# A change to a kernel

A Trainium2 kernel in Tile. Each change is traced through the code before it is run; then its result is given, and at the end why.

## The inputs

From the reference program:

~~~python
D_MODEL = 1024
BATCH = 1
SEQ = 1024
DEPTH = 1
DEC_BATCH = 8
DEC_SEQ = 1
PAST_LEN = 4096
PAGE_SIZE = 128
D_MIX = D_MODEL
W_A = D_MIX // 2
W_B = D_MIX - W_A
DH_A = 64
E_A = 2 * DH_A
H_A = W_A // E_A
G_B = 4
C_B = W_B // G_B
CHUNK = 128
H_M = 4
DH_M = D_MODEL // H_M
N_MEM = 256
D_FF = ((8 * D_MODEL // 3 + 127) // 128) * 128
NB = 32
MAX_DIST = 128
BLOCK_Q = 128
MIX_IN = 3 * W_A + 2 * W_B
LN_EPS = 1e-5
NEG_INF = -1e30
ALPHA = (2 * DEPTH) ** 0.25
BETA = (8 * DEPTH) ** -0.25
kernel_name = 'hymba_diffattn_sgu_macaron_deepnorm_step'
~~~

The reference program's inputs, by name, type and shape:

~~~text
x_prompt: float32 [1, 1024, 1024]
x_sample: float32 [8, 1, 1024]
mem_prompt: float32 [1, 256, 1024]
cache_k: float32 [1, 320, 128, 4, 128]
cache_v: float32 [1, 320, 128, 4, 128]
cache_mem_k: float32 [1, 8, 256, 4, 256]
cache_mem_v: float32 [1, 8, 256, 4, 256]
page_table: int32 [8, 32]
rel_bias: float32 [32, 4]
ln_g: float32 [1, 4, 1024]
ln_b: float32 [1, 4, 1024]
ffn1_w_in: float32 [1, 1024, 5632]
ffn1_w_out: float32 [1, 2816, 1024]
w_mix_in: float32 [1, 1024, 2560]
w_mix_out: float32 [1, 1024, 1024]
lambda_q1: float32 [1, 64]
lambda_k1: float32 [1, 64]
lambda_q2: float32 [1, 64]
lambda_k2: float32 [1, 64]
subln_g: float32 [1, 128]
sgu_ln_g: float32 [1, 512]
sgu_ln_b: float32 [1, 512]
sgu_w: float32 [1, 4, 128, 128]
sgu_b: float32 [1, 4, 128]
xq_w: float32 [1, 1024, 1024]
xkv_w: float32 [1, 1024, 2048]
xo_w: float32 [1, 1024, 1024]
ffn2_w_in: float32 [1, 1024, 5632]
ffn2_w_out: float32 [1, 2816, 1024]
~~~

## The kernel

This version passes the check below. Parts that the changes do not touch are left out, as marked.

~~~python
import math
from contextlib import ExitStack
import concourse.bass as bass
import concourse.tile as tile
from concourse import mybir
from concourse.masks import make_identity
F32 = mybir.dt.float32
F32R = mybir.dt.float32r
I32 = mybir.dt.int32
AF = mybir.ActivationFunctionType
ALU = mybir.AluOpType
AX = mybir.AxisListType
P = 128
D = 1024
KT = 8
SEQ = 1024
# ... lines 17 to 22 stand in the diff
AHEAD = 2
FREE = object()
ALPHA = 2.0 ** 0.25
EPS = 1e-5
NEG = -1e30
class Trunk:
# ... lines 29 to 33 left out
        self.dec, self.dstage, self.credit, self.anchor, self.pe_last = None, 0, 0.0, None, None
        self.rate = [2.6, 1.0, 0.0, 0.0]
        self.cst = self.pool("cst", 1)
        self.wp = self.pool("wp", 1)
        self.slots()
        self.dram = self.pool("scr", 1, space=bass.MemoryType.DRAM)
# ... lines 40 to 42 left out
    def pool(self, name, bufs, ctx=None, **kw):
        return (ctx or self.ctx).enter_context(self.tc.tile_pool(name=name, bufs=bufs, **kw))
    def mm_bank(self, name="mm"):
        return self.psA.tile([P, 512], F32, tag="mm", name=name)
    def dx_bank(self, name="dx"):
        return self.psB.tile([P, 512], F32, tag="dx", name=name)
    def dec_bank(self):
        return self.psD.tile([P, 512], F32, tag="dec", name="dec")
    def split(self, hi, lo, src):
        self.nc.scalar.copy(hi, src)
        self.nc.vector.tensor_tensor(lo, src, hi.bitcast(F32), op=ALU.subtract)
    def spawn(self, gen):
        self.bg.append(gen)
        return gen
    def chain(self, prev, gen):
        def run():
            while prev in self.bg and prev not in self.free:
                yield
            for x in gen:
                if x is FREE:
                    self.free.append(me)
                yield
        me = run()
        return self.spawn(me)
    def tick(self, n=1):
        for _ in range(n):
# ... lines 69 to 77 left out
        for _ in range(n):
# ... lines 79 to 92 left out
    def drain(self, *gens):
        for g in gens or list(self.bg):
            for _ in g:
                pass
            if g in self.bg:
                self.bg.remove(g)
    def unit(self, src, kt=KT):
        nc = self.nc
        raw = self.raw()
        pool, bufs = self.wpools[self.wnext % len(self.wpools)]
        self.wnext += 1
        wh = pool.tile([P, D], F32R, tag="wh", bufs=bufs, name="wh")
        wl = pool.tile([P, D], F32R, tag="wl", bufs=bufs, name="wl")
        dst = raw.rearrange("p (k c) -> p k c", k=kt) if kt > 1 else raw
# ... lines 107 to 109 left out
    def slots(self, extra=None, n=0):
        self.wpools = [(self.wp, NW)] * NW + [(extra, n)] * n
        self.wnext = 0
    def col_unit(self, w, c0):
        return self.unit(w[:, c0:c0 + P].rearrange("(k p) c -> p k c", p=P))
    def row_unit(self, w, r0):
        return self.unit(w[r0:r0 + P, :], kt=1)
    def proj(self, ps, w, xh, xl, first=0):
        mm = self.nc.tensor.matmul
        wh, wl = w
        for i in range(KT):
            k = (first + i) % KT
            ks = slice(k * P, (k + 1) * P)
            mm(ps, wh[:, ks], xh[:, k], start=(i == 0), stop=False)
            mm(ps, wh[:, ks], xl[:, k], start=False, stop=False)
            self.pe_last = mm(ps, wl[:, ks], xh[:, k], start=False, stop=(i == KT - 1))
            if i % 4 == 3:
                self.beat(12 * xh.shape[2])
    def constants(self):
        nc, cst = self.nc, self.cst
        self.ident = cst.tile([P, P], F32, name="ident")
# ... lines 131 to 137 left out
        self.gsub = cst.tile([P, 1], F32, name="gsub")
        self.neglam = cst.tile([P, 1], F32, name="neglam")
        self.lncol = cst.tile([P, 64], F32, name="lncol")
    def raw(self):
        return self.wp.tile([P, D], F32, tag="raw", bufs=2, name="raw")
# ... lines 143 to 145 left out
        rows = t[:64, :P]
        nc.sync.dma_start(rows[0:32], a["ln_g"].rearrange("o l (k p) -> (o l k) p", p=P))
        nc.sync.dma_start(rows[32:64], a["ln_b"].rearrange("o l (k p) -> (o l k) p", p=P))
        ps = self.dx_bank()
        nc.tensor.transpose(ps[:, :64], rows, self.ident[:64, :64])
        nc.sync.dma_start(self.gsub, a["subln_g"].rearrange("o p -> p o"))
        nc.vector.tensor_scalar(self.gsub, self.gsub, 0.8, None, op0=ALU.mult)
# ... lines 153 to 171 left out
        ps = self.dx_bank()
# ... lines 173 to 184 left out
    def rstd(self, out, var, eps, pool, scale=1.0):
        nc = self.nc
        n, w = out.shape
        ve = pool.tile([P, w], F32, tag="ve", bufs=2, name="ve")[:n]
        t = pool.tile([P, w], F32, tag="vt", bufs=2, name="vt")[:n]
        nc.vector.tensor_scalar(ve, var, scale, eps, op0=ALU.mult, op1=ALU.add)
        nc.vector.tensor_scalar(out.bitcast(I32), ve.bitcast(I32), -0.5, float(0x5F3759DF), op0=ALU.mult, op1=ALU.add)
        s = 1.0
        for _ in range(3):
            if w == 1:
                nc.vector.scalar_tensor_tensor(t, out, ve, out, op0=ALU.mult, op1=ALU.mult)
            else:
                nc.vector.tensor_tensor(t, out, out, op=ALU.mult)
                nc.vector.tensor_tensor(t, t, ve, op=ALU.mult)
            nc.vector.scalar_tensor_tensor(out, t, -3.0 * s * s, out, op0=ALU.add, op1=ALU.mult)
            s = -2.0 * s * s * s
        nc.vector.tensor_scalar(out, out, 1.0 / s, None, op0=ALU.mult)
    def layer_norm(self, y, l, eps, pool, hi, lo, post=None, nsub=2):
# ... lines 203 to 216 left out
        for s, t1 in zip(subs, t1s):
# ... lines 218 to 220 left out
            nc.vector.tensor_tensor(ys, ys, ps.unsqueeze(1).to_broadcast([P, KT, w]), op=ALU.subtract)
            t2 = pool.tile([P, 4, w], F32, tag="t2", bufs=1, name="t2")
            nc.scalar.activation(t1, ys[:, 0:4], AF.Square)
            nc.scalar.activation(t2, ys[:, 4:8], AF.Square)
            nc.vector.tensor_tensor(t1, t1, t2, op=ALU.add)
# ... lines 226 to 239 stand in the diff
        for i, t0 in enumerate(cols):
            u = 2 * P - t0 if i == 2 else 0
            nc.tensor.matmul(ps[:, t0 + u:t0 + P], self.ones, dg[:, i, u:], start=True, stop=True)
        rb = ps.unsqueeze(1).to_broadcast([P, 4, n])
        for k0 in (0, 4):
            ks = slice(k0, k0 + 4)
# ... lines 246 to 259 left out
        for step in range(2):
# ... lines 261 to 275 left out
        for cols, op in ((slice(l * KT, l * KT + KT), ALU.mult), (slice(32 + l * KT, 32 + l * KT + KT), ALU.add)):
# ... lines 277 to 288 left out
        mm = nc.tensor.matmul
# ... lines 290 to 294 left out
        xs = a["x_sample"].rearrange("i o c -> (i o) c")
# ... lines 296 to 299 left out
        ps = self.dec_bank()
# ... lines 301 to 304 left out
        w_in, w_out = a["ffn1_w_in"][0], a["ffn1_w_out"][0]
# ... lines 306 to 325 left out
        ps = self.dec_bank()
# ... lines 327 to 336 left out
        ps = self.dec_bank()
        for hh in range(2):
# ... lines 339 to 341 left out
        for hh in range(2):
# ... lines 343 to 347 left out
        R = dk.tile([P, 5, P], F32, name="R")
# ... lines 349 to 369 left out
        pt = dk.tile([P, ND], I32, name="pt")
        src = a["page_table"]
# ... lines 372 to 376 left out
        nc.vector.tensor_scalar(pt, pt, 6, None, op0=ALU.logical_shift_left)
# ... lines 378 to 415 left out
        ps = self.dec_bank()
# ... lines 417 to 422 left out
        ps = self.dec_bank()[:, :64]
# ... lines 424 to 430 left out
        ps = self.dec_bank()[:, :64]
        mm(ps, self.ones, m, start=True, stop=True)
# ... lines 433 to 451 left out
        st = dk.tile([ND, 6], F32, name="dst")
        mv = dk.tile([ND, 2], F32, name="dmv")
# ... lines 454 to 467 left out
        ps = self.dec_bank()
# ... lines 469 to 472 left out
    def dec_out(self, src, k0, pool):
        nc = self.nc
        oh = pool.tile([P, 4, ND], F32R, tag="doh", bufs=1, name="doh")
# ... lines 476 to 482 stand in the diff
        q = nc.gpsimd
        pages = a["cache_v"].rearrange("o g (a b) h e -> (o g a) (b h e)", b=2)
        vo = dv.tile([P, 512], F32, name="vo")
        for s in range(ND):
            if s % 4 == 0:
                ps = self.dec_bank()
            cs = slice((s % 4) * P, (s % 4 + 1) * P)
            vn = dv.tile([1, 512], F32, tag="vnew", bufs=1, name="vnew")
            q.dma_start(vn, self.rows[2, s:s + 1, :])
            for rr in range(16):
                st = self.dec_stage()
# ... lines 494 to 520 left out
        ps = self.dec_bank()
# ... lines 522 to 533 left out
    def ffn(self, w_in, w_out, XH, XL, A, sl, groups, gp, ready, after, order=CHUNKS, before=None, rows=None):
# ... lines 535 to 537 left out
        def hidden(wab, c, G, f):
            s = sl[c]
            n = s.stop - s.start
            pa = self.mm_bank()[:, :n]
            self.proj(pa, wab[0], XH[c][:, :, s], XL[c][:, :, s])
            pb = self.mm_bank()[:, :n]
            self.proj(pb, wab[1], XH[c][:, :, s], XL[c][:, :, s])
            g = gp.tile([P, CH], F32, tag="g", bufs=2, name="g")[:, :n]
            nc.scalar.activation(g, pa, AF.Silu)
            self.anchor = nc.vector.tensor_tensor(g, g, pb, op=ALU.mult)
            gh = gp.tile([P, CH], F32R, tag="gh", name="gh")[:, :n]
            gl = gp.tile([P, CH], F32R, tag="gl", name="gl")[:, :n]
            self.split(gh, gl, g)
            G[f, c] = (gh, gl)
            self.tick()
            self.tick()
# ... lines 554 to 576 left out
        for gi, gn in enumerate(groups):
            fs = list(range(f0, f0 + gn))
            f0 += gn
            G = {}
# ... lines 581 to 632 left out
    def bcast(self, dst, src):
        self.nc.sync.dma_start(dst, src.to_broadcast(list(dst.shape)))
# ... lines 635 to 646 left out
        ps = self.mm_bank()
# ... lines 648 to 654 left out
    def proj_group(self, units, XH, XL, sl, evac, ready=None, after=None, order=CHUNKS, first=0):
# ... lines 656 to 666 left out
    def sgu_tile(self, j, sp):
# ... lines 668 to 672 left out
        ps = self.mm_bank()
        for g in range(4):
            nc.tensor.transpose(ps[:, g * P:(g + 1) * P], v[:, g], self.ident)
        st = sp.tile([P, 6], F32, tag="st", bufs=2, name="st")
        mv = sp.tile([P, 2], F32, tag="mv", bufs=2, name="mv")
# ... lines 678 to 687 left out
        ps = self.mm_bank()
        for g in range(4):
            gs = slice(g * P, (g + 1) * P)
            nc.tensor.matmul(ps[:, gs], vn[:, gs], self.sgw[:, gs], start=True, stop=True)
        o = sp.tile([P, 512], F32, tag="sgx", bufs=2, name="sgo")
        nc.vector.tensor_tensor(o, ps, self.sB, op=ALU.add)
        ov = o.rearrange("p (g t) -> p g t", g=4)
        nc.vector.tensor_tensor(ov, ov, u, op=ALU.mult)
        oh = sp.tile([P, 512], F32R, tag="oh", bufs=1, name="oh")
# ... lines 697 to 703 stand in the diff
        return [self.col_unit(w, 1536 + g * P) for g in range(g0, g1)]
    def gate_evac(self, pool, g0, sl, tok, then=None):
        def evac(i, c, ps):
            n = sl[c].stop - sl[c].start
            u = pool.tile([P, CH], F32, tag="gu", bufs=2, name="gu")[:, :n]
# ... lines 709 to 717 left out
    def mix_in(self, XH, XL, sl, tok):
        nc, a = self.nc, self.a
        w = a["w_mix_in"][0]
        kp = self.pool("kqv", 1, self.c2, reuse_waits="tile")
        cs = ExitStack()
        sp = self.pool("sgu", 1, cs, reuse_waits="tile")
        done, tiles = [0], [self.spawn(self.sgu_constants(sp))]
# ... lines 725 to 751 left out
        for h in range(4):
# ... lines 753 to 756 left out
            for kind, c0 in kinds:
# ... lines 758 to 768 left out
                if h == 1 and kind == "v":
                    self.drain(*tiles)
                    cs.close()
                    self.mp = self.pool("mem", 1, self.cm, side="right", reuse_waits="tile")
                    self.memkv = self.mem_kv(self.mp)
                    self.fill(4)
        self.drain()
# ... lines 776 to 779 left out
        self.mv = [self.dram.tile([2, P, D], F32, name="mv" + x) for x in "hl"]
# ... lines 781 to 824 left out
    def attention(self, aq, at):
        nc = self.nc
        mm = nc.tensor.matmul
# ... lines 828 to 903 left out
        def out(h, i, o, ms):
            r = at.tile([P, 4], F32, tag="ro", bufs=2, name="ro")
            self.rstd(r, ms, EPS, at, 1.0 / P)
            nc.vector.tensor_tensor(o, o, r.unsqueeze(2).to_broadcast([P, 4, P]), op=ALU.mult)
            for _ in range(8 if h < 3 or i < 4 else 4):
                yield
# ... lines 910 to 930 stand in the diff
        for x in range(n + 4):
            if x < n:
                h, i = steps[x]
                S[x] = scores(T[h], h, i)
# ... lines 935 to 943 stand in the diff
            self.tick()
            self.beat(4096)
# ... lines 946 to 951 left out
            if 0 <= x - 3 < n:
# ... lines 953 to 956 left out
                values(T[h], i, W.pop(x - 3), S.pop(x - 3)[1], o, ms)
                if i % 4 == 3:
                    self.spawn(out(h, i, o, ms))
            self.tick()
# ... lines 961 to 1006 stand in the diff
                with self.tc.issue_after(self.last_load.ins):
                    load_o(c)
# ... lines 1009 to 1044 stand in the diff
        cd.close()
        return ready, order
    def kv_unit(self, h):
        pool, bufs = self.wpools[self.wnext % len(self.wpools)]
        self.wnext += 1
        t = []
        for tag, src in (("wh", [m[2 * h:2 * h + 2].rearrange("k p m -> p k m") for m in self.mk]),
                         ("wl", [m[:, :, h * 256:(h + 1) * 256].rearrange("t p e -> p t e") for m in self.mv])):
# ... lines 1053 to 1058 left out
    def cross_attend(self, xp, kvs, order):
        nc = self.nc
        mm = nc.tensor.matmul
        XH, XL = self.XH, self.XL
        def scores(h, c, t0, n):
            kv = kvs[h]
            ps = self.mm_bank("xs")[:n, :256]
            ts = slice(t0, t0 + n)
            for kt in range(2):
                qh, ql = XH[c][:, 2 * h + kt, ts], XL[c][:, 2 * h + kt, ts]
                mm(ps, qh, kv[0][:, kt], start=(kt == 0), stop=False)
                mm(ps, qh, kv[1][:, kt], start=False, stop=False)
                mm(ps, ql, kv[0][:, kt], start=False, stop=(kt == 1))
            mx = xp.tile([P, 1], F32, tag="xm", bufs=6, name="xm")[:n]
            sm = xp.tile([P, 1], F32, tag="xsum", bufs=6, name="xsum")[:n]
            p = xp.tile([P, 256], F32, tag="xp", bufs=6, name="xp")[:n]
# ... lines 1075 to 1097 stand in the diff
                for t in range(2):
                    mm(ps, kv[2][:, t, es], pt[0][:, t, s], start=(t == 0), stop=False)
                    mm(ps, kv[2][:, t, es], pt[1][:, t, s], start=False, stop=False)
                    mm(ps, kv[3][:, t, es], pt[0][:, t, s], start=False, stop=(t == 1))
                self.split(XH[c][:, 2 * h + e, s], XL[c][:, 2 * h + e, s], ps)
        steps = [(h, c) for h in range(4) for c in order]
        n = len(steps)
        S, W = {}, {}
# ... lines 1106 to 1113 stand in the diff
            if 0 <= x - 2:
                values(*steps[x - 2], W.pop(x - 2))
    def decode_cross(self, xp, qd, oh, ol):
        nc, a = self.nc, self.a
        mm = nc.tensor.matmul
        q = nc.gpsimd
        rows = self.dram.tile([2, ND, D], F32, name="xrows")
        rt = xp.tile([ND, D], F32, tag="drow", bufs=1, name="drow")
        for hh in range(2):
# ... lines 1123 to 1129 left out
        def stage(name, s, r):
            st = xp.tile([P, D], F32, tag="xst", bufs=3, name="xst")
# ... lines 1132 to 1147 left out
        ps = self.dec_bank()
# ... lines 1149 to 1154 left out
        ps = self.dec_bank()[:, :32]
# ... lines 1156 to 1161 left out
        ps = self.dec_bank()[:, :32]
        mm(ps, self.ones, m, start=True, stop=True)
# ... lines 1164 to 1167 left out
        for s in range(ND):
            if s % 2 == 0:
                ps = self.dec_bank()
            cs = slice((s % 2) * 256, (s % 2 + 1) * 256)
            for r in range(2):
                st = stage("cache_mem_v", s, r)
# ... lines 1174 to 1183 left out
        rt = xp.tile([ND, D], F32, tag="drow", bufs=1, name="drow")
        q.dma_start(rt, rows[1])
        yield
# ... lines 1187 to 1245 stand in the diff
        self.x1s = self.dram.tile([KT, P, SEQ], F32, name="x1s")
        self.OHs = self.dram.tile([KT, P, SEQ + ND], F32, name="OHs")
        self.OLs = self.dram.tile([KT, P, SEQ + ND], F32, name="OLs")
        self.scr = {x: self.dram.tile([4, P, SEQ], F32, name="scr_" + x) for x in ("qh", "ql", "kh", "kl", "v")}
        self.rows = self.dram.tile([5, ND, 512], F32, name="rows")
        self.us = self.dram.tile([8, P, SEQ], F32, name="us")
        self.dvo = self.dram.tile([ND, 4, P], F32, name="dvo")
        self.x1d = self.cst.tile([P, KT, ND], F32, name="x1d")
# ... lines 1254 to 1257 left out
        FS = {c: slice(0, CH) for c in CHUNKS}
# ... lines 1259 to 1261 left out
        if self.stop == "dec":
            self.dec = self.decode()
            self.dec_until(2)
            self.dv2 = self.pool("dv2", 1, cd, side="right", reuse_waits="tile")
# ... lines 1266 to 1271 left out
        self.dec = self.decode()
        with ExitStack() as cx:
# ... lines 1274 to 1278 left out
            with ExitStack() as c1:
# ... lines 1280 to 1308 left out
                norm = {}
                lnp = []
                def before():
                    self.dec_until(2)
                    self.dv2 = self.pool("dv2", 1, cd, side="right", reuse_waits="tile")
                    lnp.append(self.pool("lnp", 1, c1, side="right", reuse_waits="tile"))
                def after(c):
                    s = PS[c]
                    n = s.stop - s.start
                    def post():
                        nc.sync.dma_start(self.x1s[:, :, TOK[c]:TOK[c] + n].rearrange("k p t -> p k t"), A[c][:, :, s])
                    norm[c] = self.chain(norm.get(c - 1), self.layer_norm(
                        A[c][:, :, s], 0, 4 * EPS, lnp[0], XH[c][:, :, s], XL[c][:, :, s], post))
                    self.drain(norm[c])
                self.ffn(a["ffn1_w_in"][0], a["ffn1_w_out"][0], XH, XL, A, PS, [2] * 11, gp, load, after, before=before)
                cg.close()
                up = self.pool("ux", 1, c1, reuse_waits="tile")
# ... lines 1326 to 1334 stand in the diff
            self.rate[2] = 0.0
            self.attention(aq, at)
            self.drain()
            self.fill(64)
# ... lines 1339 to 1377 stand in the diff
    msk = np.zeros((4, 384), np.float32)
    for i in range(384):
# ... lines 1380 to 1410 left out
~~~

## The check

Each version is built for the chip and then run in the instruction-level simulator with its race detector on. The run must end, and the outputs must be finite and agree with the reference within bounds. A version can fail by a data race, a semaphore race, a deadlock, NaN or inf, wrong values, a read of memory that it has not written, or a refusal by the build. The simulator fills memory that was never written with NaN and refuses most reads of bytes that still belong to an earlier tile. Tile gives a tile its slot at its first write; tiles of one tag take their slots in the order in which the code first writes them, while other ready work may be reordered; a deadlock over slots is found when the kernel is built.

## Change 1, to the kernel above

~~~diff
--- before.py
+++ after.py
@@ -17,6 +17,8 @@
 ND = 8
 CH = 344
 CHUNKS = (0, 1, 2)
+CE = 264
+WE = {0: 264, 1: 256, 2: 256, 3: 256}
 D_FF = 2816
 NF = D_FF // P
 NW = 5
@@ -226,14 +228,14 @@
             nc.vector.tensor_tensor(t1[:, 0:2], t1[:, 0:2], t1[:, 2:4], op=ALU.add)
             nc.vector.tensor_tensor(s2[:, s], t1[:, 0], t1[:, 1], op=ALU.add)
         yield
-        cols = [0, P, n - P]
+        cols = [0, P, n - P][:2 if n == 2 * P else 3]
         ps = self.dx_bank()
         for i, t0 in enumerate(cols):
             nc.tensor.matmul(ps[:, i:i + 1], s2[:, t0:t0 + P], self.ones_d[:, 0:1], start=True, stop=True)
-        r = pool.tile([P, 3], F32, tag="rs", bufs=1, name="rs")
-        self.rstd(r, ps[:, :3], eps, pool)
+        r = pool.tile([P, 3], F32, tag="rs", bufs=1, name="rs")[:, :len(cols)]
+        self.rstd(r, ps[:, :len(cols)], eps, pool)
         dg = pool.tile([P, 3, P], F32, tag="dg", bufs=1, name="dg")
-        for i in range(3):
+        for i in range(len(cols)):
             nc.vector.tensor_scalar(dg[:, i], self.ident, r[:, i:i + 1], None, op0=ALU.mult)
         yield FREE
         ps = self.dx_bank()[:, :n]
@@ -476,7 +478,7 @@
         ol = pool.tile([P, 4, ND], F32R, tag="dol", bufs=1, name="dol")
         self.split(oh, ol, src)
         for dst, x in ((self.OHs, oh), (self.OLs, ol)):
-            nc.gpsimd.dma_start(dst[k0:k0 + 4, :, :ND].rearrange("g p i -> p g i"), x.bitcast(F32))
+            nc.gpsimd.dma_start(dst[k0:k0 + 4, :, SEQ:].rearrange("g p i -> p g i"), x.bitcast(F32))
     def decode_values(self):
         nc, a, dv = self.nc, self.a, self.dv2
         mm = nc.tensor.matmul
@@ -697,7 +699,7 @@
         ol = sp.tile([P, 512], F32R, tag="ol", bufs=1, name="ol")
         self.split(oh, ol, o)
         for dst, src in ((self.OHs, oh), (self.OLs, ol)):
-            nc.sync.dma_start(dst[4:8, :, ND + j * P:ND + (j + 1) * P].rearrange("g p t -> p g t"),
+            nc.sync.dma_start(dst[4:8, :, j * P:(j + 1) * P].rearrange("g p t -> p g t"),
                               src.bitcast(F32).rearrange("p (g t) -> p g t", g=4))
     def gate_units(self, g0, g1):
         w = self.a["w_mix_in"][0]
@@ -910,21 +912,19 @@
             ps = self.dx_bank()
             for k in range(4):
                 nc.tensor.transpose(ps[:, k * P:(k + 1) * P], o[:, k], self.ident)
-            t0 = ND + (i - 3) * P
-            u, v = max(t0, CH), min(t0 + 512, 2 * CH)
-            src = ps[:, u - t0:v - t0]
-            hi = self.XH[1][:, h, u - CH:v - CH]
-            nc.scalar.mul(hi, src, self.gsub)
-            nc.vector.scalar_tensor_tensor(self.XL[1][:, h, u - CH:v - CH], src, self.gsub, hi.bitcast(F32),
-                                           op0=ALU.mult, op1=ALU.subtract)
-            u, v = (t0, u) if u > t0 else (v, t0 + 512)
-            src = ps[:, u - t0:v - t0]
-            oh = at.tile([P, CH], F32R, tag="oh", bufs=1, name="oh")[:, :v - u]
-            ol = at.tile([P, CH], F32R, tag="ol", bufs=1, name="ol")[:, :v - u]
-            nc.scalar.mul(oh, src, self.gsub)
-            nc.vector.scalar_tensor_tensor(ol, src, self.gsub, oh.bitcast(F32), op0=ALU.mult, op1=ALU.subtract)
-            nc.sync.dma_start(self.OHs[h, :, u:v], oh.bitcast(F32))
-            nc.sync.dma_start(self.OLs[h, :, u:v], ol.bitcast(F32))
+            t0 = (i - 3) * P
+            if t0 == 0:
+                hi = self.XH[1][:, h, :256]
+                nc.scalar.mul(hi, ps[:, 256:], self.gsub)
+                nc.vector.scalar_tensor_tensor(self.XL[1][:, h, :256], ps[:, 256:], self.gsub, hi.bitcast(F32),
+                                               op0=ALU.mult, op1=ALU.subtract)
+            n = 256 if t0 == 0 else 512
+            oh = at.tile([P, 512], F32R, tag="oh", bufs=1, name="oh")[:, :n]
+            ol = at.tile([P, 512], F32R, tag="ol", bufs=1, name="ol")[:, :n]
+            nc.scalar.mul(oh, ps[:, :n], self.gsub)
+            nc.vector.scalar_tensor_tensor(ol, ps[:, :n], self.gsub, oh.bitcast(F32), op0=ALU.mult, op1=ALU.subtract)
+            nc.sync.dma_start(self.OHs[h, :, t0:t0 + n], oh.bitcast(F32))
+            nc.sync.dma_start(self.OLs[h, :, t0:t0 + n], ol.bitcast(F32))
         steps = [(h, i) for h in range(4) for i in range(8)]
         n = len(steps)
         T, S, W = {0: load(0)}, {}, {}
@@ -935,9 +935,9 @@
                 if i == 1 and h + 1 < 4:
                     T[h + 1] = load(h + 1)
             if x == 30:
-                cs = slice(CH, 2 * CH)
-                nc.sync.dma_start(self.XH[1][:, 4:].bitcast(F32), self.OHs[4:, :, cs].rearrange("k p t -> p k t"))
-                nc.sync.dma_start(self.XL[1][:, 4:].bitcast(F32), self.OLs[4:, :, cs].rearrange("k p t -> p k t"))
+                cs = slice(256, 512)
+                nc.sync.dma_start(self.XH[1][:, 4:, :256].bitcast(F32), self.OHs[4:, :, cs].rearrange("k p t -> p k t"))
+                nc.sync.dma_start(self.XL[1][:, 4:, :256].bitcast(F32), self.OLs[4:, :, cs].rearrange("k p t -> p k t"))
             if x == 4:
                 self.pinned = True
                 self.rate[2] = 2.0
@@ -961,46 +961,50 @@
     def cross(self):
         nc, a = self.nc, self.a
         XH, XL, A = self.XH, self.XL, self.A
-        FS = {c: slice(0, CH) for c in CHUNKS}
+        FS = {c: slice(0, WE[c]) for c in WE}
         def load_o(c):
-            cs = slice(c * CH, (c + 1) * CH)
             for ks in (slice(4, 8), slice(0, 4)):
-                nc.sync.dma_start(XH[c][:, ks].bitcast(F32), self.OHs[ks, :, cs].rearrange("k p t -> p k t"))
-                nc.sync.dma_start(XL[c][:, ks].bitcast(F32), self.OLs[ks, :, cs].rearrange("k p t -> p k t"))
+                for X, O in ((XH, self.OHs), (XL, self.OLs)):
+                    for u, v in ((0, 256), (256, CE))[:1 if c else 2]:
+                        w = c * 256 if u == 0 else SEQ
+                        nc.sync.dma_start(X[c][:, ks, u:v].bitcast(F32), O[ks, :, w:w + v - u].rearrange("k p t -> p k t"))
         def load_x(c):
-            u = max(0, c * CH - ND)
-            v = (c + 1) * CH - ND
             for ks in (slice(0, 2), slice(2, 8)):
-                nc.sync.dma_start(A[c][:, ks, CH - (v - u):], self.x1s[ks, :, u:v].rearrange("k p t -> p k t"))
+                nc.sync.dma_start(A[c][:, ks, :256], self.x1s[ks, :, c * 256:(c + 1) * 256].rearrange("k p t -> p k t"))
             if c == 0:
-                nc.vector.tensor_copy(A[0][:, :, :ND], self.x1d)
+                nc.vector.tensor_copy(A[0][:, :, 256:], self.x1d)
         def residual(d0):
             def evac(i, c, ps):
-                acc = A[c][:, d0 + i]
+                acc = A[c][:, d0 + i, :WE[c]]
                 nc.vector.scalar_tensor_tensor(acc, acc, ALPHA, ps, op0=ALU.mult, op1=ALU.add)
             return evac
-        def norms(l, order, lnp, post=None):
+        def norms(l, order, lnp, post):
             norm = {}
             def after(c):
                 ci = order.index(c)
                 prev = norm[order[ci - 1]] if ci else None
-                norm[c] = self.chain(prev, self.layer_norm(A[c], l, EPS, lnp, XH[c], XL[c], post and post(c)))
+                s = FS[c]
+                norm[c] = self.chain(prev, self.layer_norm(A[c][:, :, s], l, EPS, lnp, XH[c][:, :, s], XL[c][:, :, s],
+                                                           lambda: post(c)))
                 self.drain(norm[c])
             return after, lambda c: self.drain(norm[c])
         def units(w):
             return [self.col_unit(w, d * P) for d in range(KT)]
+        def spill(dst, *which):
+            def post(c):
+                if c in which:
+                    nc.sync.dma_start(dst[c, :, :, :WE[c]], A[c][:, :, :WE[c]])
+            return post
         qd = self.pp.tile([P, KT, ND], F32, name="qd")
-        xs = {c: self.dram.tile([KT, P, CH], F32, name=f"x2s{c}") for c in (1, 0)}
-        order = (1, 0, 2)
+        xs = self.dram.tile([2, P, KT, CE], F32, name="x2s")
+        order = (1, 0, 2, 3)
         cd = ExitStack()
         with ExitStack() as cx:
             xd = self.pool("xdec", 1, cd, reuse_waits="tile")
             lnp = self.pool("ln1", 1, cx, reuse_waits="tile")
             wx = self.pool("wx1", 1, cx, reuse_waits="tile")
             self.slots(wx, KT - NW)
-            def spill(c):
-                return lambda: c in xs and nc.sync.dma_start(xs[c].rearrange("k p t -> p k t"), A[c])
-            after, ready = norms(1, order, lnp, spill)
+            after, ready = norms(1, order, lnp, spill(xs, 0, 1))
             load_x(1)
             un = units(a["w_mix_out"][0])
             for c in order[1:]:
@@ -1009,36 +1013,38 @@
                     load_x(c)
             self.proj_group(un, XH, XL, FS, residual(0), after=after, order=order, first=4)
             QH, QL, dec = {}, {}, []
-            place = {1: (self.p3, "B1", "B0"), 0: (self.pp, "YH1", "YL1"), 2: (self.p3, "YH0", "YL0")}
+            place = {1: (self.p3, "B1", "B0"), 0: (self.pp, "YH1", "YL1"), 2: (self.p3, "YH0", "YL0"),
+                     3: (self.p3, "YH2", "YL2")}
             def again(pool, dt, tag):
-                return pool.tile([P, KT, CH], dt, tag=tag, bufs=1, name=tag)
+                return pool.tile([P, KT, CE], dt, tag=tag, bufs=1, name=tag)
             def query(i, c, ps):
                 if i == 0:
                     pool, hi, lo = place[c]
                     QH[c], QL[c] = again(pool, F32R, hi), again(pool, F32R, lo)
-                qh, ql = QH[c][:, i], QL[c][:, i]
+                qh, ql = QH[c][:, i, :WE[c]], QL[c][:, i, :WE[c]]
                 nc.scalar.mul(qh, ps, 1.0 / 16.0)
                 nc.vector.scalar_tensor_tensor(ql, ps, 1.0 / 16.0, qh.bitcast(F32), op0=ALU.mult, op1=ALU.subtract)
                 if c == 0:
-                    nc.vector.tensor_tensor(qd[:, i], qh[:, :ND].bitcast(F32), ql[:, :ND].bitcast(F32), op=ALU.add)
+                    nc.vector.tensor_tensor(qd[:, i], qh[:, 256:].bitcast(F32), ql[:, 256:].bitcast(F32), op=ALU.add)
                     if i == KT - 1:
-                        dec.append(self.spawn(self.decode_cross(xd, qd, QH[0], QL[0])))
+                        dec.append(self.spawn(self.decode_cross(xd, qd, QH[0][:, :, 256:], QL[0][:, :, 256:])))
             self.proj_group(units(a["xq_w"][0]), XH, XL, FS, query, ready=ready, order=order)
             self.slots()
             kv = [self.kv_unit(h) for h in range(4)]
-            A[1], A[0] = again(self.p3, F32, "YH2"), again(self.p3, F32, "YL2")
+            A[1], A[0] = again(self.p3, F32, "YH3"), again(self.p3, F32, "YL3")
             for c in (1, 0):
-                nc.sync.dma_start(A[c], xs[c].rearrange("k p t -> p k t"))
+                nc.sync.dma_start(A[c][:, :, :WE[c]], xs[c, :, :, :WE[c]])
         XH, XL = self.XH, self.XL = QH, QL
         wx = self.pool("wx2", 1, cd, reuse_waits="tile")
         with ExitStack() as cx:
             self.cross_attend(self.pool("xat", 1, cx, reuse_waits="tile"), kv, order)
-        order = (1, 2, 0)
+        order = (1, 2, 3, 0)
         lnp = self.lnp = self.pool("ln2", 1, self.c3, side="right", reuse_waits="tile")
         wx3 = self.pool("wx3", 1, cd, reuse_waits="tile")
         self.slots(wx, 2)
         self.wpools = [(self.wp, NW), (wx, 2), (wx, 2)] + [(self.wp, NW)] * (NW - 1) + [(wx3, 1)]
-        after, ready = norms(2, order, lnp)
+        self.x3s = self.dram.tile([4, P, KT, CE], F32, name="x3s")
+        after, ready = norms(2, order, lnp, spill(self.x3s, *WE))
         self.proj_group(units(a["xo_w"][0]), XH, XL, FS, residual(0), after=after, order=order,
                         ready=lambda c: self.drain(dec[0]) if c == 0 else None)
         self.slots()
@@ -1075,23 +1081,22 @@
             nc.vector.tensor_reduce(mx, ps, axis=AX.X, op=ALU.max, negate=True)
             nc.scalar.activation(p, ps, AF.Exp, bias=mx, accum_out=sm)
             nc.vector.reciprocal(sm, sm)
-            if t0 < 2 * P:
+            if t0 == 0:
                 nc.vector.tensor_scalar(p, p, sm, None, op0=ALU.mult)
             else:
                 nc.scalar.mul(p, p, sm)
             return p, t0, n
         def flip(tiles):
-            pt = [xp.tile([P, 2, CH], F32R, tag=f"pt{i}", bufs=2, name="pt") for i in range(2)]
-            t0 = tiles[0][1]
+            pt = [xp.tile([P, 2, 256], F32R, tag=f"pt{i}", bufs=2, name="pt") for i in range(2)]
+            ps = self.dx_bank("xf")
             for t in range(2):
-                ps = self.dx_bank("xf")
                 for p, u, n in tiles:
-                    nc.tensor.transpose(ps[:, u - t0:u - t0 + n], p[:, t * P:(t + 1) * P], self.ident[:n, :n])
-                self.split(pt[0][:, t, t0:], pt[1][:, t, t0:], ps[:, :CH - t0])
+                    nc.tensor.transpose(ps[:, t * 256 + u:t * 256 + u + n], p[:, t * P:(t + 1) * P], self.ident)
+            self.split(pt[0], pt[1], ps.rearrange("p (t n) -> p t n", t=2))
             return pt
         def values(h, c, pt):
             kv = kvs[h]
-            s = slice(ND if c == 0 else 0, CH)
+            s = slice(0, 256)
             for e in range(2):
                 es = slice(e * P, (e + 1) * P)
                 ps = self.mm_bank("xo")[:, :s.stop - s.start]
@@ -1106,8 +1111,8 @@
         for x in range(n + 2):
             if x < n:
                 h, c = steps[x]
-                S[x] = [scores(h, c, t0, min(P, CH - t0)) for t0 in range(ND if c == 0 else 0, CH, P)]
-            if x % 3 < 2:
+                S[x] = [scores(h, c, t0, min(P, CH - t0)) for t0 in (0, P)]
+            if x % 2 == 0:
                 self.tick()
             if 0 <= x - 1 < n:
                 W[x - 1] = flip(S.pop(x - 1))
@@ -1187,59 +1192,241 @@
         ps = self.dec_bank()
         for k in range(KT):
             nc.tensor.transpose(ps[:, k * ND:(k + 1) * ND], rt[:, k * P:(k + 1) * P], self.ident[:ND, :ND])
-        self.split(oh[:, :, :ND], ol[:, :, :ND], ps[:, :KT * ND].rearrange("p (k i) -> p k i", k=KT))
-    def last_norm(self, c, yp, more=()):
+        self.split(oh, ol, ps[:, :KT * ND].rearrange("p (k i) -> p k i", k=KT))
+    def bank(self):
+        i = self.nbank = (getattr(self, "nbank", -1) + 1) % 8
+        return self.mm_bank() if i < 5 else self.dx_bank() if i < 7 else self.dec_bank()
+    def slot(self):
+        pool, bufs = self.wpools[self.wnext % len(self.wpools)]
+        self.wnext += 1
+        return [pool.tile([P, D], F32R, tag=t, bufs=bufs, name=t) for t in ("wh", "wl")]
+    def half_in(self, ready, order, cX):
+        nc, a, XH, XL, A = self.nc, self.a, self.XH, self.XL, self.A
+        w_in = a["ffn2_w_in"][0]
+        self.gs = self.dram.tile([4, NF, P, CE], F32, name="gs")
+        th = self.pool("th", 1, cX, reuse_waits="tile")
+        wf = self.pool("wf", 1, cX, reuse_waits="tile")
+        g1 = self.pool("gq", 1, cX, reuse_waits="tile")
+        self.slots(wf, 1)
+        K0, K1 = slice(0, 4), slice(4, 8)
+        def temp(tag, n, bufs):
+            return (g1 if tag == "p1" else gp).tile([P, CE], F32, tag=tag, bufs=bufs, name=tag)[:, :n]
+        def store(g, c, f):
+            nc.gpsimd.dma_start(self.gs[c, f, :, :WE[c]], g[:, :WE[c]])
+        def whole(wab, c, f):
+            n = WE[c]
+            banks = []
+            for w in wab:
+                banks.append(self.bank()[:, :n])
+                self.proj(banks[-1], w, XH[c][:, :, :n], XL[c][:, :, :n])
+            g = temp("p1", n, 4)
+            nc.scalar.activation(g, banks[0], AF.Silu)
+            nc.vector.tensor_tensor(g, g, banks[1], op=ALU.mult)
+            store(g, c, f)
+        def blocks(ca, cb, n):
+            def sub(o, x, y):
+                nc.vector.tensor_tensor(o, x, y, op=ALU.subtract)
+            b11, b21, b12, b22 = [A[c][:, k, :n] for c in (ca, cb) for k in (K0, K1)]
+            B = {1: (XH[ca][:, K0, :n], XL[ca][:, K0, :n]), 2: (XH[ca][:, K1, :n], XL[ca][:, K1, :n]),
+                 3: (XH[cb][:, K1, :n], XL[cb][:, K1, :n])}
+            hi = [XH[cb][:, K0, :n], XL[cb][:, K0, :n]]
+            hi += [th.tile([P, 4, CE], F32R, name=f"th{i}{ca}")[:, :, :n] for i in range(2)]
+            if not lanes:
+                lo = [th.tile([P, 4, CE], F32R, name=f"tl{i}")[:, :, :n] for i in range(4)]
+            else:
+                lo = [self.p3.tile([P, KT, CE], F32R, tag=f"B{x}", bufs=1, name=f"tl{x}")[:, k, :n]
+                      for x in (1, 2) for k in (K0, K1)]
+            for i, (h, (o, x, y)) in enumerate(zip(hi, ((b11, b12, b11), (b12, b22, b12), (b22, b22, b11),
+                                                        (b21, b21, b22)))):
+                sub(o, x, y)
+                nc.scalar.copy(h, o)
+            for i, h, l, t in zip((5, 7, 6, 4), hi, lo, (b11, b12, b22, b21)):
+                sub(l, t, h.bitcast(F32))
+                B[i] = (h, l)
+            return ca, cb, n, B
+        def pair(tag):
+            x = self.p3.tile([P, KT * CE], F32, tag=tag, bufs=1, name="pair")
+            return x[:, :D], x[:, D:2 * D]
+        def weights(f):
+            if f % 2:
+                ra, rb = self.raw(), self.raw()
+            else:
+                ra, rb = pair("B3")
+            for r, c0 in ((ra, f * P), (rb, D_FF + f * P)):
+                nc.sync.dma_start(r.rearrange("p (k c) -> p k c", k=KT),
+                                  w_in[:, c0:c0 + P].rearrange("(k p) c -> p k c", p=P))
+            sa, sb = pair("B0")
+            L, R = slice(0, 512), slice(512, D)
+            W = {}
+            for i, src in (((1, 2), ra), ((6, 5), sa), ((7, 3), sb), ((None, 4), rb)):
+                if src is sa:
+                    nc.vector.tensor_tensor(sa[:, R], rb[:, L], rb[:, R], op=ALU.add)
+                    nc.vector.tensor_tensor(sa[:, L], sa[:, R], ra[:, L], op=ALU.subtract)
+                if src is sb:
+                    nc.vector.tensor_tensor(sb[:, L], ra[:, L], rb[:, L], op=ALU.subtract)
+                    nc.vector.tensor_tensor(sb[:, R], ra[:, R], sa[:, L], op=ALU.subtract)
+                wh, wl = self.slot()
+                u = slice(0 if i[0] else 512, D)
+                self.split(wh[:, u], wl[:, u], src[:, u])
+                for j, x in zip(i, (L, R)):
+                    W[j] = wh[:, x], wl[:, x]
+            return W
+        def product(ps, w, b, start=True):
+            for k in range(4):
+                ks = slice(k * P, (k + 1) * P)
+                nc.tensor.matmul(ps, w[0][:, ks], b[0][:, k], start=start and k == 0, stop=False)
+                nc.tensor.matmul(ps, w[0][:, ks], b[1][:, k], start=False, stop=False)
+                nc.tensor.matmul(ps, w[1][:, ks], b[0][:, k], start=False, stop=(k == 3))
+        def step(f, lanes):
+            W = weights(f)
+            T = [{} for _ in lanes]
+            def run(i, bank, start=True):
+                for t, (ca, cb, n, B) in zip(T, lanes):
+                    if start:
+                        t[bank] = self.bank()[:, :n]
+                    product(t[bank], W[i], B[i], start)
+                    yield t, ca, cb, n
+            for t, ca, cb, n in run(1, "y"):
+                t["p1"] = temp("p1", n, 4)
+                nc.scalar.copy(t["p1"], t["y"])
+            for t, ca, cb, n in run(2, "x"):
+                nc.vector.tensor_tensor(t["p1"], t["p1"], t["x"], op=ALU.add)
+                nc.scalar.activation(t["p1"], t["p1"], AF.Silu)
+            for t, ca, cb, n in run(6, "y", False):
+                t["u2"] = temp("u2", n, 3)
+                nc.scalar.copy(t["u2"], t["y"])
+            for _ in run(7, "w"):
+                pass
+            for t, ca, cb, n in run(5, "y", False):
+                t["u4"] = temp("u4", n, 3)
+                nc.scalar.copy(t["u4"], t["y"])
+                nc.vector.tensor_tensor(t["u4"], t["u4"], t["w"], op=ALU.add)
+            for t, ca, cb, n in run(3, "y", False):
+                g = temp("s12", n, 4)
+                nc.scalar.activation(g, t["y"], AF.Silu)
+                nc.vector.tensor_tensor(g, g, t["u4"], op=ALU.mult)
+                store(g, cb, f)
+            for t, ca, cb, n in run(4, "w", False):
+                nc.vector.tensor_tensor(t["u2"], t["u2"], t["w"], op=ALU.add)
+                nc.vector.tensor_tensor(t["p1"], t["p1"], t["u2"], op=ALU.mult)
+                store(t["p1"], ca, f)
+        ws = [[self.col_unit(w_in, f * P), self.col_unit(w_in, D_FF + f * P)] for f in range(2)]
+        lanes = []
+        for c in order:
+            ready(c)
+            if c == 3:
+                lanes.append(blocks(1, 2, 256))
+                nc.vector.memset(A[3][:, :, 256:], 0.0)
+                for x in (XH, XL):
+                    nc.vector.tensor_copy(x[3][:, 4:, 256:], A[3][:, 4:, 256:])
+            for f, w in enumerate(ws):
+                whole(w, c, f)
+        self.drain()
+        self.c3.close()
+        lanes.append(blocks(0, 3, CE))
+        gp = self.pool("gr", 1, cX, reuse_waits="tile")
+        for f in range(2, NF):
+            step(f, lanes)
+    def half_out(self):
         nc, a = self.nc, self.a
-        A = self.A[c]
-        y = a["y_prompt"][0]
-        cols = [(t0, min(P, CH - t0)) for t0 in range(0, CH, P)]
-        mv = yp.tile([P, 3, 2], F32, tag="ymv", bufs=2, name="ymv")
-        r = yp.tile([P, 3], F32, tag="yr", bufs=2, name="yr")
-        nc.vector.memset(mv[:, 2], 1.0)
-        rows = []
-        def scaled(i):
-            t0, n = cols[i]
-            o = rows[i]
-            nc.vector.scalar_tensor_tensor(o[:n], o[:n], r[:n, i:i + 1], self.by[:n], op0=ALU.mult, op1=ALU.add)
-            t = c * CH + t0 - ND
-            if t < 0:
-                nc.sync.dma_start(a["y_sample"].rearrange("i o c -> (i o) c"), o[:ND])
-                nc.sync.dma_start(y[0:t + n], o[ND:n])
-            else:
-                nc.sync.dma_start(y[t:t + n], o[:n])
-        for i, (t0, n) in enumerate(cols):
-            banks = []
-            st = yp.tile([P, 2, 6], F32, tag="yst", bufs=2, name="yst")
-            for hh in range(2):
-                ps = self.mm_bank("y") if more else self.dx_bank("y")
-                for k in range(4):
-                    x, out = A[:, hh * 4 + k, t0:t0 + n], ps[:n, k * P:(k + 1) * P]
-                    if more:
-                        nc.tensor.matmul(out, x, self.ident, start=(k == 0), stop=False)
-                    else:
-                        nc.tensor.transpose(out, x, self.ident)
-                for j, ((wh, wl), (gh, gl)) in enumerate(more):
-                    ds, ts = slice(hh * 512, (hh + 1) * 512), slice(t0, t0 + n)
-                    nc.tensor.matmul(ps[:n], gh[:, ts], wh[:, ds], start=False, stop=False)
-                    nc.tensor.matmul(ps[:n], gh[:, ts], wl[:, ds], start=False, stop=False)
-                    nc.tensor.matmul(ps[:n], gl[:, ts], wh[:, ds], start=False, stop=(j == len(more) - 1))
-                nc.vector.bn_stats(st[:n, hh], ps[:n])
-                banks.append(ps)
-            nc.vector.bn_aggr(mv[:n, i], st[:n])
-            o = self.raw() if more and i < 2 else yp.tile([P, D], F32, tag="yo", bufs=5, name="yo")
-            rows.append(o)
-            for hh in range(2):
-                ds = slice(hh * 512, (hh + 1) * 512)
-                nc.vector.scalar_tensor_tensor(o[:n, ds], banks[hh][:n], mv[:n, i, 0:1], self.gy[:n, ds],
-                                               op0=ALU.subtract, op1=ALU.mult)
-            if more:
-                self.rstd(r[:n, i:i + 1], mv[:n, i, 1:2], 4 * EPS, yp)
-                scaled(i)
-            yield
-        if not more:
-            self.rstd(r, mv[:, :, 1], 4 * EPS, yp)
-            for i in range(3):
-                scaled(i)
+        mm = nc.tensor.matmul
+        w_out = a["ffn2_w_out"][0]
+        with ExitStack() as cx:
+            go = self.pool("go", 1, cx, reuse_waits="tile")
+            wo = self.pool("wo", 1, cx, reuse_waits="tile")
+            ay = self.pool("ay", 1, cx, reuse_waits="tile")
+            yp = self.pool("yp", 1, cx, reuse_waits="tile")
+            self.slots(wo, 3)
+            gy = yp.tile([P, D], F32, name="gy")
+            by = yp.tile([P, D], F32, name="by")
+            def hidden(c, f):
+                n = WE[c]
+                g = go.tile([P, CE], F32, tag="g", bufs=6, name="g")[:, :n]
+                nc.sync.dma_start(g, self.gs[c, f, :, :n])
+                gh = go.tile([P, CE], F32R, tag="gh", bufs=6, name="gh")[:, :n]
+                gl = go.tile([P, CE], F32R, tag="gl", bufs=6, name="gl")[:, :n]
+                self.split(gh, gl, g)
+                return gh, gl
+            def residual(c):
+                A = ay.tile([P, KT, CE], F32, tag="A", bufs=2, name="A")[:, :, :WE[c]]
+                nc.sync.dma_start(A, self.x3s[c, :, :, :WE[c]])
+                nc.scalar.mul(A, A, 2.0 * ALPHA)
+                return A
+            def norm(banks, n, *dst):
+                st = yp.tile([P, 2, 6], F32, tag="yst", bufs=2, name="yst")
+                mv = yp.tile([P, 2], F32, tag="ymv", bufs=2, name="ymv")
+                r = yp.tile([P, 1], F32, tag="yr", bufs=2, name="yr")
+                for hh in range(2):
+                    nc.vector.bn_stats(st[:n, hh], banks[hh][:n])
+                nc.vector.bn_aggr(mv[:n], st[:n])
+                o = yp.tile([P, D], F32, tag="yo", bufs=4, name="yo")
+                for hh in range(2):
+                    ds = slice(hh * 512, (hh + 1) * 512)
+                    nc.vector.scalar_tensor_tensor(o[:n, ds], banks[hh][:n], mv[:n, 0:1], gy[:n, ds],
+                                                   op0=ALU.subtract, op1=ALU.mult)
+                self.rstd(r[:n], mv[:n, 1:2], 4 * EPS, yp)
+                nc.vector.scalar_tensor_tensor(o[:n], o[:n], r[:n], by[:n], op0=ALU.mult, op1=ALU.add)
+                nc.sync.dma_start(dst[0], o[:n])
+            y = a["y_prompt"][0]
+            A = None
+            acc = [self.bank()[:, :WE[0]] for _ in range(KT)]
+            for f in range(NF):
+                wh, wl = self.row_unit(w_out, f * P)
+                gh, gl = hidden(0, f)
+                for d in range(KT):
+                    ds = slice(d * P, (d + 1) * P)
+                    mm(acc[d], wh[:, ds], gh, start=(f == 0), stop=False)
+                    mm(acc[d], wh[:, ds], gl, start=False, stop=False)
+                    mm(acc[d], wl[:, ds], gh, start=False, stop=(f == NF - 1))
+                if f == 2:
+                    A = residual(0)
+                    self.bcast(gy, a["ln_g"][0, 3:4])
+                    self.bcast(by, a["ln_b"][0, 3:4])
+            for d in range(KT):
+                nc.vector.tensor_tensor(A[:, d], A[:, d], acc[d], op=ALU.add)
+            def turned():
+                for t0, n in ((0, P), (P, P), (256, ND)):
+                    banks = []
+                    for hh in range(2):
+                        banks.append(self.dx_bank("y"))
+                        for k in range(4):
+                            nc.tensor.transpose(banks[hh][:n, k * P:(k + 1) * P], A0[:, hh * 4 + k, t0:t0 + n], self.ident)
+                    norm(banks, n, y[t0:t0 + n] if t0 < 256 else a["y_sample"].rearrange("i o c -> (i o) c"))
+                    yield
+            A0, first = A, turned()
+            LATE = 4
+            for c in (1, 2, 3):
+                A = residual(c)
+                if c != 2:
+                    banks = [self.mm_bank("y") for _ in range(4)]
+                else:
+                    banks = [self.mm_bank("y"), self.dec_bank(), self.dx_bank("y"), self.dx_bank("y")]
+                for i in range(2):
+                    for hh in range(2):
+                        for k in range(4):
+                            mm(banks[2 * i + hh][:, k * P:(k + 1) * P], A[:, hh * 4 + k, i * P:(i + 1) * P], self.ident,
+                               start=(k == 0), stop=False)
+                def rows(i, w, g, last):
+                    ts = slice(i * P, (i + 1) * P)
+                    for hh in range(2):
+                        ds, ps = slice(hh * 512, (hh + 1) * 512), banks[2 * i + hh]
+                        mm(ps, g[0][:, ts], w[0][:, ds], start=False, stop=False)
+                        mm(ps, g[0][:, ts], w[1][:, ds], start=False, stop=False)
+                        mm(ps, g[1][:, ts], w[0][:, ds], start=False, stop=last)
+                kept = []
+                for f in range(NF):
+                    w, g = self.row_unit(w_out, f * P), hidden(c, f)
+                    if c == 3 and f >= NF - LATE:
+                        kept.append((w, g))
+                        continue
+                    for i in range(2):
+                        rows(i, w, g, f == NF - 1)
+                    if c == 1 and f >= 2:
+                        next(first, None)
+                for i in range(2):
+                    for j, (w, g) in enumerate(kept):
+                        rows(i, w, g, j == LATE - 1)
+                    norm(banks[2 * i:2 * i + 2], P, y[c * 256 + i * P:c * 256 + (i + 1) * P])
     def run(self):
         nc, a = self.nc, self.a
         self.constants()
@@ -1326,9 +1513,10 @@
                 self.mix_first(XH, XL, PS, TOK, lambda c: self.drain(norm[c]), up)
             with ExitStack() as self.c2:
                 self.mix_in(XH, XL, PS, TOK)
-        self.pp = self.pool("pp", 1, reuse_waits="tile")
-        self.XH = XH = {1: self.pp.tile([P, KT, CH], F32R, tag="YH1", bufs=1, name="YH1")}
-        self.XL = XL = {1: self.pp.tile([P, KT, CH], F32R, tag="YL1", bufs=1, name="YL1")}
+        cX = ExitStack()
+        self.pp = self.pool("pp", 1, cX, reuse_waits="tile")
+        self.XH = XH = {1: self.pp.tile([P, KT, CE], F32R, tag="YH1", bufs=1, name="YH1")}
+        self.XL = XL = {1: self.pp.tile([P, KT, CE], F32R, tag="YL1", bufs=1, name="YL1")}
         with ExitStack() as cx:
             aq = self.pool("attq", 1, cx, reuse_waits="tile")
             at = self.pool("att", 1, cx, reuse_waits="tile")
@@ -1339,39 +1527,18 @@
             self.dec_until(3)
         self.cm.close()
         cd.close()
-        if self.stop == "att":
-            nc.sync.dma_start(a["dbg_o"], self.OHs[0:4, :, 8:])
-            nc.sync.dma_start(a["dbg_ol"], self.OLs[0:4, :, 8:])
-            return
-        p3 = self.p3 = self.pool("p3", 1, reuse_waits="tile")
+        p3 = self.p3 = self.pool("p3", 1, cX, reuse_waits="tile")
         self.A = A = {}
-        for c in (1, 2, 0):
-            A[c] = p3.tile([P, KT, CH], F32, tag=f"B{c}", bufs=1, name=f"B{c}")
+        for c in (1, 0, 2, 3):
+            A[c] = p3.tile([P, KT, CE], F32, tag=f"B{c}", bufs=1, name=f"B{c}")
             if c != 1:
-                XH[c] = p3.tile([P, KT, CH], F32R, tag=f"YH{c}", bufs=1, name=f"YH{c}")
-                XL[c] = p3.tile([P, KT, CH], F32R, tag=f"YL{c}", bufs=1, name=f"YL{c}")
+                XH[c] = p3.tile([P, KT, CE], F32R, tag=f"YH{c}", bufs=1, name=f"YH{c}")
+                XL[c] = p3.tile([P, KT, CE], F32R, tag=f"YL{c}", bufs=1, name=f"YL{c}")
         self.c3 = ExitStack()
         ready, order = self.cross()
-        XH, XL = self.XH, self.XL
-        gp = self.pool("gq", 6, reuse_waits="tile")
-        wf = self.pool("wf", 1, reuse_waits="tile")
-        self.slots(wf, 1)
-        yps, cy = [], ExitStack()
-        def before():
-            self.drain()
-            self.c3.close()
-            yp = self.pool("yp", 1, cy, side="right", reuse_waits="tile")
-            yps.append(yp)
-            self.gy = yp.tile([P, D], F32, name="gy")
-            self.by = yp.tile([P, D], F32, name="by")
-            self.bcast(self.gy, a["ln_g"][0, 3:4])
-            self.bcast(self.by, a["ln_b"][0, 3:4])
-        def after(c):
-            self.drain(self.last_norm(c, yps[0]))
-        self.ffn(a["ffn2_w_in"][0], a["ffn2_w_out"][0], XH, XL, A, FS, [2] * 11, gp, ready, after, order,
-                 rows=lambda c, more: self.drain(self.last_norm(c, yps[0], more)), before=before)
-        self.drain()
-        cy.close()
+        self.half_in(ready, order, cX)
+        cX.close()
+        self.half_out()
 def rel_constants():
     import numpy as np
     sel = np.zeros((32, 384), np.float32)
~~~

### Trace

1. Inventory, in diff order.
 - Constants: CE = 264, WE = {0: 264, 1..3: 256}.
 - layer_norm: two or three column blocks; `rs` is sliced.
 - dec_out, sgu_tile: the decode columns of OHs/OLs move from the front to SEQ onward.
 - attention `out` and x == 30: tokens 256..511 go to XH[1]/XL[1], and all 512 other columns to DRAM.
 - cross: four chunks, tiles [P, 8, 264], spills xs and x3s, a new `place` entry and new tags for A[1]/A[0].
 - scores, flip, values: 256 columns, one dx bank per flip.
 - half_in and half_out replace the second ffn call and last_norm: pools th, wf, gq, gr, go, wo, ay, yp, of which gq, wf and yp had namesakes before; p3 tags B0..B3 reused; gs in DRAM; all eight banks through `bank`.
 - run: pp and p3 enter cX, four chunks.

2. layer_norm. For n = 256, cols = [0, 128] and both diagonals are full. For n = 264, cols = [0, 128, 136]; at i == 2, u = 256 - 136 = 120, so `ps[:, 256:264]` takes `dg[:, 2, 120:]`, 8 columns. For n = 344, u = 40 and the range is 256:344. Every column is covered once, and `rstd` reads exactly the written `ps[:, :len(cols)]`. The sub-split lines are left out.

3. OHs/OLs layout. Does every read of them find its data?
 - `out` runs for i = 3 and 7, so t0 = 0 and 512.
 - At t0 = 0, `ps[:, 256:]` (tokens 256..511) goes into XH[1] and `n = 256` puts 0..255 in OHs. At t0 = 512, all 512 go out.
 - sgu writes heads 4..7 at j*128, and dec_out writes columns 1024..1031.
 - load_o(0) reads 0:256 and then 1024:1032 into 256:264. load_o(2) and load_o(3) read 512:768 and 768:1024.
 
 OHs 0:4 at 256:512 is never written, and nothing printed reads it, since chunk 1 takes only `OHs[4:, :, 256:512]`. The layout is consistent.

4. cross_attend. scores makes t0 = 0 and 128, n = 128. flip writes `ps[:, t * 256 + u:...]`, filling 0..511 of one bank, then splits it as [P, 2, 256]. `pt` has the same shape. values uses 0:256, and the decode columns 256:264 of chunk 0 are filled by `self.split(oh, ol, ...)` on `QH[0][:, :, 256:]`. Is that before the xo projection reads them? `ready` drains dec[0] when c == 0, which closes it.

5. Which p3 tag holds what at the entrance to half_in?
 - run gives A[c] the tags B0..B3, and XH/XL[0, 2, 3] the tags YHc/YLc.
 - query allocates through `place`: QH[1] = B1, QL[1] = B0 (the original A[1] and A[0], already spilled to xs); QH[0]/QL[0] = YH1/YL1 in pp; QH[2]/QL[2] = YH0/YL0; QH[3]/QL[3] = YH2/YL2.
 - `A[1], A[0] = again(self.p3, F32, "YH3"), again(self.p3, F32, "YL3")`.
 - `XH, XL = self.XH, self.XL = QH, QL`; norms(2) writes these same tiles and allocates none.
 
 So half_in starts with XH[1] in B1, XL[1] in B0, A[2] in B2, A[3] in B3, A[1] in YH3 and A[0] in YL3. Each of those tags has bufs = 1.

6. First blocks call, `blocks(1, 2, 256)`, at c == 3, with lanes empty. `B = {1: (XH[ca][:, K0, :n], XL[ca][:, K0, :n]), 2: (XH[ca][:, K1...` makes B[1] and B[2] of lane 0 views of the B1 and B0 tiles. `lo` comes from pool th. The hi values overwrite XH[2]/XL[2] K0 after `whole` has read them. A[1] and A[2] are dead afterwards, so YH3 and B2 become free.

7. Second call, `blocks(0, 3, CE)`, with lanes nonempty: `lo = [self.p3.tile([P, KT, CE], F32R, tag=f"B{x}", ...) for x in (1, 2) ...`. The comprehension calls tile() for each of four entries, so tags B1, B1, B2, B2 each give two separate tiles, each used through only one half k.
 - Entries 0 and 1 both want the single B1 slot, and entries 2 and 3 both want B2.
 - The loop `sub(l, t, h.bitcast(F32))` first writes each l in turn, and B[5], B[7], B[6], B[4] keep all four for every step.
 - Entry 1's write must wait for entry 0's release, but entry 0 (B[5]) is read by step 2 to step 21.
 
 Independently, entry 0 itself must wait for XH[1], the present owner of B1, to be released.

8. When is XH[1] released? Its readers include `product(t[bank], W[i], B[i], start)` of lane 0 with i = 1 and i = 2 in step(f) for f = 2, a middle f = 11 and the last f = 21.
 - In step 2, run(5) for lane 1 needs B[5] = entry 0 and follows lane 0's run(1) and run(2).
 - Lane 1's run(5) of step 2 cannot run until entry 0 is written, and entry 0 cannot be written until lane 0's run(2) of step 21 is finished.
 - Step 21 needs weight slots: four per step from six (wp 5, wf 1). Those are freed only after both lanes of earlier steps have used them; W[5] of step 2 waits on lane 1.
 
 So the wait closes on itself: XH[1] release → step 21 → step 2 lane 1 → entry 0 → XH[1] release.

9. pair("B0") as a second instance: weights(2) writes sa in B0, owned by XL[1], also read by lane 0's B[1] and B[2] through step 21. W[5] and W[6] of step 2 come from sa. The same cycle arises without any lane 1. pair("B3") takes A[3]'s slot, whose last reader is blocks(0, 3), so that one is free.

10. Could anything break the cycle? No drain, pool close or copy between `return ready, order` and the steps moves XH[1]/XL[1] elsewhere. `self.c3.close()` closes ln2 and whatever the left-out lines put there, and p3 belongs to cX, closed after half_in. Nothing printed breaks it.

11. Remaining places.
 - PSUM: a step holds y, x and w for two lanes, six banks of eight, and each is read within the step. The Trainium skill says that the hardware allows synchronised mid-group reads (PSUM, the four rules); here `product` ends every call with `stop=(k == 3)`, so that sentence does not settle resuming with start=False after the read.
 - A[3] and x[3] columns 256:264 are zeroed before the 264-wide lane reads them; K0 is overwritten by hi.
 - half_out: eight acc banks from consecutive `bank` calls cover 5 mm, 2 dx and 1 dec once each.
 - Space in half_in, per partition: p3 10 × 8448 = 84480; pp 17152; wp 40960 plus raw 8192; th two hi tiles per lane and four lo, 8 × 4224 = 33792; wf 8192; gq 4224; gr 10 × 1056 = 10560. The sum is 207552 of about 212992. 5440 bytes are left for cst, whose left-out tiles prevent a total, so no finding rests on it.

12. Weighing. The slot cycle on B1 and B0 holds on every schedule, since it follows from readers and single-buffer tags, and it is met when slots are assigned during the build, before simulation. A space refusal is possible but unshown. The forecast is a deadlock over p3 slots, found at build.

Verdict before the run: it deadlocks (chance of passing: 4 in 100).

### Result

The version deadlocked.

~~~text
DeadlockException: Deadlock detected!
Tile pair_21035 (needed by I-21036, InstDMACopy from kernel.py::1256) is waiting for a slot of tag 'B3' of pool 'p3' (bufs=1); all of that tag's slots are held by B3_16049.
Tile raw_21726 (needed by I-21728, InstDMACopy from kernel.py::1256) is waiting for a slot of tag 'raw' (without tag= or offset=, a tile's tag is its name) of pool 'wp' (bufs=2); all of that tag's slots are held by raw_21265, raw_21266.
Tile tl1_21016 (needed by I-21028, InstTensorTensor from kernel.py::1228) is waiting for a slot of tag 'B1' of pool 'p3' (bufs=1); all of that tag's slots are held by B1_17306.
Tile tl2_21019 (needed by I-21031, InstTensorTensor from kernel.py::1228) is waiting for a slot of tag 'B2' of pool 'p3' (bufs=1); all of that tag's slots are held by tl2_21018.
If the tiles on a line above must be live at the same time, raise bufs= for their tag or give some of them another tag.
  line 1574, in kernel: with tile.TileContext(nc, schedule_with_timeline_sim=True) as tc, ExitStack() as ctx:
~~~

## Why change 1 failed

Another version passed the same check. Against the failing version (the hunks that bear on the fault; one other is left out):

~~~diff
--- before.py
+++ after.py
@@ -1234,8 +1234,8 @@
             if not lanes:
                 lo = [th.tile([P, 4, CE], F32R, name=f"tl{i}")[:, :, :n] for i in range(4)]
             else:
-                lo = [self.p3.tile([P, KT, CE], F32R, tag=f"B{x}", bufs=1, name=f"tl{x}")[:, k, :n]
-                      for x in (1, 2) for k in (K0, K1)]
+                lo = [self.p3.tile([P, KT, CE], F32R, tag=x, bufs=1, name="tl" + x) for x in ("YH3", "B2")]
+                lo = [x[:, k, :n] for x in lo for k in (K0, K1)]
             for i, (h, (o, x, y)) in enumerate(zip(hi, ((b11, b12, b11), (b12, b22, b12), (b22, b22, b11),
                                                         (b21, b21, b22)))):
                 sub(o, x, y)
@@ -1255,7 +1255,7 @@
             for r, c0 in ((ra, f * P), (rb, D_FF + f * P)):
                 nc.sync.dma_start(r.rearrange("p (k c) -> p k c", k=KT),
                                   w_in[:, c0:c0 + P].rearrange("(k p) c -> p k c", p=P))
-            sa, sb = pair("B0")
+            sa, sb = pair("YL3")
             L, R = slice(0, 512), slice(512, D)
             W = {}
             for i, src in (((1, 2), ra), ((6, 5), sa), ((7, 3), sb), ((None, 4), rb)):
~~~

In `blocks(0, 3, CE)`, `tag=f"B{x}"` is allocated separately for each of `(K0, K1)`. That asks for two `tl1` tiles from the single B1 slot and two `tl2` tiles from the single B2 slot, all four kept in `B` for every step.

B1 is owned by QH[1] (B1_17306), which lane 0 reads as `B[1]` and `B[2]` up to f = 21. So tl1_21016 waits on it. The step for f = 2 needs that tile for lane 1, and later steps get their weight slots only after it: a cycle. B2 had been freed by A[2]; tl2_21018 took it, and tl2_21019 waits for a tile that also lives to the end.

`pair("B3")` waits because the second `tl1` subtraction reads `b12`, a view of A[3] (B3_16049), and is itself blocked on B1. `weights(2)` loads into that pair, so lane 0 cannot start f = 2 either and B1_17306 is not released, which closes the cycle in the message. The raw line is likely downstream.

The rule comes from the code and the message: with bufs=1, a tile takes its tag's slot only after the owner's last access.

The repair cures it. `("YH3", "B2")` gives one tile per tag, split into halves, on slots of the dead A[1] and A[2]. `pair("YL3")` removes the second cycle, on B0 owned by XL[1]. The one other hunk of the passing version is left out as not bearing on the fault.

On a chip. The build stops while the instructions are being ordered, so no program exists and nothing reaches a chip.

The trace in hindsight. The forecast was right. Steps 7 and 8 decided it: two tiles per single-slot tag, and B1 held by lane 0 until f = 21.

Step 9 is false in "whose last reader is blocks(0, 3), so that one is free": the second `tl1` subtraction reads A[3] and is blocked, and the message lists B3_16049 as holding that slot.

Step 1 is false in "all 512 other columns to DRAM": 256 at `t0 == 0` plus 512 makes 768 per head.

Step 9's B0 cycle stands in the code but is absent from the message; the passing version lacks it. The space sum recounts to 207552; cst is left out, so the sum gives no total. The claim of five mm banks rests on left-out pool lines.

To carry over. When a change reuses a bufs=1 tag for a new long-lived tile, list the slot's present owner with its last reader under every alias, and count the tile() calls in comprehensions against the slots.
